# A change to a kernel

A Trainium2 kernel in Tile. Each change is traced through the code before it is run; then its result is given, and at the end why.

## The inputs

From the reference program:

~~~python
D_MODEL = 1024
BATCH = 1
SEQ = 256
DEPTH = 2
GRID_W = 64
CTX_LEN = 256
HEAD_DIM = 64
ROPE_BASE = 10000.0
Q_BLOCK = 128
NORM_EPS = 1e-6
LN_EPS = 1e-5
CONV_CH = D_MODEL // 2
CONV_WIDTH = 31
GQA_HEADS = (D_MODEL // 2) // HEAD_DIM
GQA_KV_HEADS = GQA_HEADS // 4
GQA_GROUP = GQA_HEADS // GQA_KV_HEADS
GQA_Q_W = GQA_HEADS * HEAD_DIM
GQA_KV_W = GQA_KV_HEADS * HEAD_DIM
EVEN_IN = 2 * CONV_CH + GQA_Q_W + 2 * GQA_KV_W
EVEN_MIX = CONV_CH + GQA_Q_W
DIFF_HEADS = D_MODEL // (2 * HEAD_DIM)
DIFF_V_DIM = 2 * HEAD_DIM
DIFF_QK_W = DIFF_HEADS * 2 * HEAD_DIM
ODD_IN = 3 * DIFF_QK_W
FFN_DIM = (7 * D_MODEL) // 2
N_EXPERTS = 8
TOP_K = 2
N_EVEN = (DEPTH + 1) // 2
N_ODD = DEPTH // 2
kernel_name = 'hybrid_conv_gqa_diffattn_moe_dit'
_drawn_inputs = setup_inputs
def setup_inputs(seed: int = 0) -> dict:
    key = jax.random.key(seed)
    ks = iter(jax.random.split(key, 32))
    f32 = jnp.float32
    D, F = D_MODEL, FFN_DIM
    def nrm(shape, scale):
        return jax.random.normal(next(ks), shape, f32) * scale
    def gain(shape):
        return 1.0 + nrm(shape, 0.02)
    return {
        'x': nrm((BATCH, SEQ, D), 1.0),
        'c': nrm((BATCH, D), 1.0),
        'ctx': nrm((BATCH, CTX_LEN, D), 1.0),
        'c_ctx': nrm((D,), 1.0),
        'ada_w': nrm((DEPTH, D, 6 * D), 0.5 * D ** -0.5),
        'ada_b': nrm((DEPTH, 6 * D), 0.02),
        'norm1_g': gain((DEPTH, D)),
        'norm2_g': gain((DEPTH, D)),
        'ev_w_in': nrm((N_EVEN, D, EVEN_IN), D ** -0.5),
        'ev_conv_w': nrm((N_EVEN, CONV_WIDTH, CONV_CH), CONV_WIDTH ** -0.5),
        'ev_ln_g': gain((N_EVEN, CONV_CH)),
        'ev_ln_b': nrm((N_EVEN, CONV_CH), 0.02),
        'ev_q_norm_g': gain((N_EVEN, HEAD_DIM)),
        'ev_k_norm_g': gain((N_EVEN, HEAD_DIM)),
        'ev_w_out': nrm((N_EVEN, EVEN_MIX, D), EVEN_MIX ** -0.5),
        'ev_ffn_wg': nrm((N_EVEN, D, F), D ** -0.5),
        'ev_ffn_wu': nrm((N_EVEN, D, F), D ** -0.5),
        'ev_ffn_wd': nrm((N_EVEN, F, D), F ** -0.5),
        'od_w_in': nrm((N_ODD, D, ODD_IN), D ** -0.5),
        'od_lam': nrm((N_ODD, 4, HEAD_DIM), 0.1),
        'od_subln_g': gain((N_ODD, DIFF_V_DIM)),
        'od_w_out': nrm((N_ODD, DIFF_HEADS * DIFF_V_DIM, D), (DIFF_HEADS * DIFF_V_DIM) ** -0.5),
        'od_router_w': nrm((N_ODD, D, N_EXPERTS), D ** -0.5),
        'od_moe_wg': nrm((N_ODD, N_EXPERTS, D, F), D ** -0.5),
        'od_moe_wu': nrm((N_ODD, N_EXPERTS, D, F), D ** -0.5),
        'od_moe_wd': nrm((N_ODD, N_EXPERTS, F, D), F ** -0.5),
        'final_norm_g': gain((D,)),
    }
def setup_inputs(seed=0):
    import zlib
    import numpy as np
    out = dict(_drawn_inputs(seed))
    spreads = {}
    factors = {'norm1_g': 5.401,
     'norm2_g': 3.923,
     'ev_ln_g': 8.0,
     'ev_ln_b': 8.0,
     'ev_q_norm_g': 8.0,
     'ev_k_norm_g': 8.0,
     'od_lam': 3.533,
     'od_subln_g': 8.0,
     'final_norm_g': 2.783}
    for name, (base, spread) in spreads.items():
        noise = np.random.default_rng([zlib.crc32(name.encode()), seed]).standard_normal(out[name].shape)
        drawn = base * np.exp(spread * noise) if base else spread * noise
        out[name] = __import__('jax').numpy.asarray(drawn.astype(out[name].dtype))
    for name, factor in factors.items():
        out[name] = (out[name] * factor).astype(out[name].dtype)
    return out
~~~

## The kernel

This version passes the check below. Parts that the changes do not touch are left out, as marked.

~~~python
import math
from contextlib import ExitStack
import numpy as np
import concourse.bass as bass
import concourse.tile as tile
from concourse import mybir
from concourse.masks import make_identity
F32 = mybir.dt.float32
F32R = mybir.dt.float32r
I32 = mybir.dt.int32
AF = mybir.ActivationFunctionType
OP = mybir.AluOpType
AX = mybir.AxisListType
D = 1024
F = 3584
NE = 8
LAM_INIT = 0.8 - 0.6 * float(np.exp(-0.3))
class Stream:
    def __init__(self, nc, pool, source, order, raw):
        self.nc, self.pool, self.source = nc, pool, source
        self.rawfree = list(raw)
        self.log = []
        self.order = order
        self.tiles, self.left, self.parts = {}, {}, {}
        self.free = [(f"whi{i}", f"wlo{i}") for i in range(4)]
        self.home = set(self.free)
        self.slot = {}
        self.pending = []
        if order is not None:
            self.dmas = list(dict.fromkeys(r[1] for r in order))
            self.splits = [r[1:] for r in order if r[0] == "s"]
            self.next_dma = self.next_split = 0
    def start(self):
        if self.order is not None:
            self.pump()
    def more(self, tags):
        self.free += tags
        self.home |= set(tags)
    def fewer(self, tags):
        self.home -= set(tags)
        self.free = [t for t in self.free if t in self.home]
    def more_raw(self, slots):
        self.rawfree += slots
        self.start()
    def load(self, key):
        t = self.rawfree.pop(0)
        src = self.source(key)
        self.nc.sync.dma_start(t.rearrange("p (a b) -> p a b", a=src.shape[1]), src)
        self.tiles[key] = t
        self.left[key] = 2
    def pump(self):
        while self.next_dma < len(self.dmas):
            if not self.rawfree:
                break
            self.load(self.dmas[self.next_dma])
            self.next_dma += 1
    def used(self, key, n=1):
        self.left[key] -= n
        if self.left[key] == 0:
            self.rawfree.append(self.tiles[key])
        if self.order is not None:
            self.pump()
    def raw(self, key):
        self.log.append(("n", key))
        if self.order is None and key not in self.tiles:
            self.load(key)
        assert key in self.tiles, key
        return self.tiles[key]
    def split(self, key, half):
        assert key in self.tiles, key
        assert self.free, key
        src = self.tiles[key][:, half * 1024:(half + 1) * 1024]
        tags = self.free.pop(0)
        hi = self.pool.tile([128, 1024], F32R, name="whi", tag=tags[0], bufs=1)
        lo = self.pool.tile([128, 1024], F32R, name="wlo", tag=tags[1], bufs=1)
        self.nc.scalar.copy(hi, src)
        self.parts[key, half] = (hi, lo)
        self.slot[key, half] = tags
        self.pending.append((key, src, hi, lo))
    def low(self):
        while self.pending:
            key, src, hi, lo = self.pending.pop(0)
            self.nc.vector.tensor_tensor(lo, src, hi.bitcast(F32), op=OP.subtract)
            self.used(key)
    def step(self, n=1):
        if self.order is None:
            return
        self.low()
        while n > 0 and self.free and self.next_split < len(self.splits):
            key, half = self.splits[self.next_split]
            if key not in self.tiles:
                return
            self.split(key, half)
            self.next_split += 1
            n -= 1
    def get(self, key, half):
        self.log.append(("s", key, half))
        if self.order is None:
            if key not in self.tiles:
                self.load(key)
            self.split(key, half)
            self.low()
        else:
            while (key, half) not in self.parts:
                k = self.splits[self.next_split]
                if k[0] not in self.tiles:
                    self.low()
                self.split(*k)
# ... lines 109 to 112 left out
    def done(self, key, *halves):
        for h in halves:
            self.parts.pop((key, h))
            tags = self.slot.pop((key, h))
            if tags in self.home:
                self.free.append(tags)
def build(nc, tc, a, out, order, dbg=None, stop=None):
    ctx = ExitStack()
    pool = ctx.enter_context(tc.tile_pool(name="sb", bufs=1))
    psum = ctx.enter_context(tc.tile_pool(name="ps", bufs=1, space=bass.MemoryType.PSUM))
    ctx.enter_context(tc.manual_schedule())
    def T(shape, name, dt=F32, tag=None, bufs=1):
        return pool.tile(shape, dt, name=name, tag=tag or name, bufs=bufs)
    PB = {"mm": 4, "tr": 2, "av": 1, "ad": 1}
    def PS(tag, shape=None):
        t = psum.tile([128, 512], F32, name=tag, tag=tag, bufs=PB[tag])
        return t
    def W(name="w", n=512):
        t = pool.tile([128, 640], F32, name=name, tag="w", bufs=3)
        return t[:, :n]
    def SM(n, name="sm", dt=F32):
        return pool.tile([128, n], dt, name=name, tag=f"sm{n}_{dt}", bufs=12)
    dump = (lambda n, t: dbg(n, t)) if dbg else (lambda n, t: None)
    mm = nc.tensor.matmul
    def mm3(o, L, R, first, last):
        mm(o, L[0], R[0], start=first, stop=False)
        mm(o, L[0], R[1], start=False, stop=False)
        mm(o, L[1], R[0], start=False, stop=last)
    def parts(hi, lo, src):
        nc.scalar.copy(hi, src)
        nc.vector.tensor_tensor(lo, src, hi.bitcast(F32), op=OP.subtract)
# ... lines 144 to 187 left out
    def load_x():
        x = [T([128, 1024], f"x{t}") for t in range(4)]
        for t in range(4):
            nc.sync.dma_start(x[t], a["x" if t < 2 else "ctx"][0, (t % 2) * 128:(t % 2) * 128 + 128])
        return x
    X = load_x()
# ... lines 194 to 199 left out
    def bc(src, n, name):
        t = T([128, n], name)
        dq(t, bass.AP(tensor=src.tensor, offset=src.offset, ap=[[0, 128], [1, n]]))
        return t
# ... lines 204 to 207 left out
    U = cst[:, 0:128]
# ... lines 209 to 215 left out
    def tr(o, i):
        nc.tensor.transpose(o, i, ident[:i.shape[0], :i.shape[0]])
# ... lines 218 to 228 left out
    nc.scalar.activation(s32.rearrange("p k s -> p s k"), p[:, 0:16].rearrange("p (s k) -> p s k", s=2), AF.Silu)
    nc.vector.tensor_copy(lnT, p[:, 16:24])
    nc.vector.tensor_copy(prmT, p[:, 128:256])
    nc.vector.tensor_copy(s4[:, :, 0:2], s32)
    nc.vector.tensor_tensor(s4[:, :, 2:4], s32, s4[:, :, 0:2].bitcast(F32), op=OP.subtract)
    cw = T([128, 4, 31], "cw")
    p = PS("tr")
    for j in range(4):
        tr(p[:, j * 128:j * 128 + 31], cwn[:, j * 128:(j + 1) * 128])
    nc.vector.tensor_copy(cw, p.rearrange("p (j w) -> p j w", j=4)[:, :, 0:31])
    mod = {}
    def ada(l, m, native):
        t = T([128, 8, 2], f"mod{l}{m}")
        for cb in range(4):
            key = ("ada", l, m * 4 + cb)
            if cb % 2 == 0:
                ps = PS("ad")
            o = ps[:, (cb % 2) * 256:(cb % 2) * 256 + 256]
            if native:
                r = ws.raw(key).rearrange("p (k n) -> p k n", k=8)
                for k in range(8):
                    mm(o[0:2], s32[:, k, :], r[:, k, :], start=k == 0, stop=k == 7)
                    if k == 3:
                        yield
                ws.used(key, 2)
            else:
                for h in range(2):
                    un = [x.rearrange("p (k n) -> p k n", k=4) for x in ws.get(key, h)]
                    for k in range(4):
                        for q in range(2):
                            mm(o, s4[:, h * 4 + k, :], un[q][:, k, :], start=h == 0 and k == 0 and q == 0,
                               stop=h == 1 and k == 3 and q == 1)
                    ws.done(key, h)
                    ws.step()
                    if h == 0:
                        yield
            if cb % 2 == 0:
                yield
                continue
            nr = 2 if native else 4
            row = W("row")
            nc.scalar.copy(row[0:nr], ps[0:nr])
            yield
            ps = PS("ad")
            for j in range(4):
                tr(ps[:, j * nr:(j + 1) * nr], row[0:nr, j * 128:(j + 1) * 128])
            j0 = (cb // 2) * 4
            b0 = l * 48 + m * 8 + j0
            bias = prmT[:, b0:b0 + 4].unsqueeze(2).to_broadcast([128, 4, 2])
            if native:
                nc.vector.tensor_tensor(t[:, j0:j0 + 4], ps[:, 0:8].rearrange("p (j s) -> p j s", j=4), bias, op=OP.add)
            else:
                nc.vector.tensor_reduce(t[:, j0:j0 + 4], ps[:, 0:16].rearrange("p (j h s) -> p j s h", j=4, h=2),
                                        op=OP.add, axis=AX.X)
                nc.vector.tensor_tensor(t[:, j0:j0 + 4], t[:, j0:j0 + 4], bias, op=OP.add)
            yield
        mod[l, m] = t
    def run(g, n=10 ** 9):
        for _ in range(n):
            try:
                next(g)
            except StopIteration:
                return False
        return True
    def norm_cols(l, which):
        g = prmT[:, 96 + 16 * which + 8 * l:96 + 16 * which + 8 * l + 8].unsqueeze(2).to_broadcast([128, 8, 2])
        A = T([128, 8, 2], f"nA{l}{which}")
        nc.vector.scalar_tensor_tensor(A, mod[l, 1 + 3 * which], 1.0, g, op0=OP.add, op1=OP.mult)
        return A, mod[l, 3 * which]
    def gates(l, m, ns, g):
        for s in range(ns):
            for h in range(2):
                p = PS("tr")
                for j in range(4):
                    c = mod[l, m][:, h * 4 + j, s:s + 1]
                    mm(p[:, j * 128:(j + 1) * 128], c.to_broadcast([128, 128]), ident, start=True, stop=True)
                nc.scalar.copy(g[s][:, h * 512:(h + 1) * 512], p)
                yield
    def powm(src, n, scale, eps):
        v = SM(n, "v")
        nc.vector.tensor_scalar(v, src, scale, eps, op0=OP.mult, op1=OP.add)
        r = SM(n, "r")
        nc.gpsimd.tensor_tensor(r, v, mhalf[:, :n], op=OP.pow)
        return r
    def rms_rows(ts, xn):
        for i, t in enumerate(ts):
            ss = SM(1, "ss")
            nc.scalar.activation(xn[i], X[t], AF.Square, accum_out=ss)
            r = powm(ss, 1, 1.0 / D, 1e-6)
            nc.vector.tensor_scalar(xn[i], X[t], r, None, op0=OP.mult)
            yield
    def xn_tiles(n):
        c = [T([128, 2, 1024], "xnA", tag="cA")] + ([T([128, 2, 1024], "xnB", tag="cB")] if n > 2 else [])
        return [c[i // 2][:, i % 2, :] for i in range(n)]
    def norm_T(xn, AB, hi, lo, dst=None):
        A, B = AB
        n = len(xn)
        prev = None
        for k in range(8):
            p = [PS("mm") for _ in range(n // 2)]
            for t in range(n):
                tr(p[t // 2][:, (t % 2) * 128:(t % 2) * 128 + 128], xn[t][:, k * 128:(k + 1) * 128])
            h = W("h", n * 128) if dst is None else dst[:, k]
            nc.scalar.activation(h[:, 0:256], p[0][:, 0:256], AF.Identity, scale=A[:, k, 0:1], bias=B[:, k, 0:1])
            if n > 2:
                nc.vector.tensor_scalar(h[:, 256:512], p[1][:, 0:256], A[:, k, 1:2], B[:, k, 1:2], op0=OP.mult,
                                        op1=OP.add)
            yield k, h
            if hi is not None:
                if prev is not None:
                    parts(hi[:, k - 1, :], lo[:, k - 1, :], prev)
                prev = h
        if hi is not None:
            parts(hi[:, 7, :], lo[:, 7, :], prev)
    def new_h(name):
        return (T([128, 8, 512], name + "hi", F32R, tag="hThi"), T([128, 8, 512], name + "lo", F32R, tag="hTlo"))
    xn = xn_tiles(4)
    run(ada(0, 1, False))
    a00, rr = ada(0, 0, False), rms_rows(range(4), xn)
    for i in range(100):
        more = run(a00, 2)
        if i >= 1:
            run(rr, 1)
        if not more:
            break
    run(rr)
    hT = new_h("hT")
    for _ in norm_T(xn, norm_cols(0, 0), *hT):
        ws.step()
    dump("hT0", hT[0].bitcast(F32))
    if stop == "norm1":
        ctx.close()
        return ws
    ypad = T([128, 4, 2, 286], "ypad", tag="cA")
    for j in range(4):
        nc.gpsimd.memset(ypad[:, j, :, 0:15], 0.0)
        nc.gpsimd.memset(ypad[:, j, :, 271:286], 0.0)
    def ag(col, banks):
        for i in range(4):
            un = [t.rearrange("p (k n) -> p k n", k=2) for t in ws.get(("win", col, i // 2), i % 2)]
            for kt in range(2):
                k = i * 2 + kt
                for j in range(4):
                    mm3(banks[j], [t[:, kt, j * 128:(j + 1) * 128] for t in un], [t[:, k, :] for t in hT],
                        k == 0, k == 7)
            ws.done(("win", col, i // 2), i % 2)
            ws.step()
    ba = [PS("mm") for _ in range(4)]
    ag(0, ba)
    for j in range(4):
        nc.scalar.copy(ypad[:, j, :, 15:271], ba[j].rearrange("p (s n) -> p s n", s=2))
    bg = [PS("tr"), PS("tr"), PS("av"), PS("ad")]
    ag(1, bg)
    for j in range(4):
        sg = W("sg")
        nc.scalar.activation(sg, bg[j], AF.Sigmoid)
        y = ypad[:, j, :, 15:271]
        nc.vector.tensor_tensor(y, y, sg.rearrange("p (s n) -> p s n", s=2), op=OP.mult)
    dump("ypad", ypad)
    cacc = T([128, 4, 2, 256], "cacc", tag="cB")
    NP = 20
    cpool = {}
    def conv_v():
        for j in range(4):
            nc.vector.tensor_scalar(cacc[:, j], ypad[:, j, :, 0:256], cw[:, j, 0:1], None, op0=OP.mult)
            yield
            for w in range(1, 31 - NP):
                nc.vector.scalar_tensor_tensor(cacc[:, j], ypad[:, j, :, w:w + 256], cw[:, j, w:w + 1], cacc[:, j],
                                               op0=OP.mult, op1=OP.add)
                yield
            while (j, "done") not in cpool:
                run(convp, 1)
            nc.vector.tensor_tensor(cacc[:, j], cacc[:, j], cpool[j].rearrange("p (s n) -> p s n", s=2), op=OP.add)
            yield
    def conv_p():
        todo = [(j, w) for j in range(4) for w in range(31 - NP, 31)]
        prod = {}
        def product(i):
            j, w = todo[i]
            first = w == 31 - NP
            o = pool.tile([128, 512], F32, name="cp", tag="ptlo" if first else "pthi", bufs=2)
            nc.scalar.activation(o.rearrange("p (s n) -> p s n", s=2), ypad[:, j, :, w:w + 256], AF.Copy,
                                 scale=cw[:, j, w:w + 1])
            if first:
                cpool[j] = o
            prod[i] = o
        product(0)
        for i, (j, w) in enumerate(todo):
            if i + 1 < len(todo):
                product(i + 1)
            if w > 31 - NP:
                nc.gpsimd.tensor_tensor(cpool[j], cpool[j], prod.pop(i), op=OP.add)
            if w == 30:
                cpool[j, "done"] = True
            yield
    convg, convp = conv_v(), conv_p()
    CG = T([128, 2, 2, 64], "CG")
    SG = T([128, 2, 2, 64], "SG")
    half = lambda ap, h: ap.rearrange("... (x h i) -> ... x h i", x=2, h=2)[..., h, :]
    for i, g in enumerate((gq, gk)):
        for t in range(2):
            nc.gpsimd.tensor_tensor(CG[:, i, t], ropc[:, 0, t], g, op=OP.mult)
            gv = g.rearrange("p (x h i) -> p x h i", x=2, h=2)
            sv = ropc[:, 1, t].rearrange("p (x h i) -> p x h i", x=2, h=2)
            ov = SG[:, i, t].rearrange("p (x h i) -> p x h i", x=2, h=2)
            for h in range(2):
                nc.gpsimd.tensor_tensor(ov[:, :, h, :], sv[:, :, h, :], gv[:, :, 1 - h, :], op=OP.mult)
    def rope(o, x, cos, sin, nh, tmp):
        x3 = x.rearrange("p (h d) -> p h d", d=64)
        o3 = o.rearrange("p (h d) -> p h d", d=64)
        t5 = tmp.rearrange("p (h x f i) -> p h x f i", h=nh, x=2, f=2)
        x5 = x.rearrange("p (h x f i) -> p h x f i", h=nh, x=2, f=2)
        s4_ = sin.rearrange("p (x f i) -> p x f i", x=2, f=2)
        for f in range(2):
            sb = s4_[:, :, f, :].unsqueeze(1).to_broadcast([128, nh, 2, 16])
            nc.vector.tensor_tensor(t5[:, :, :, f, :], x5[:, :, :, 1 - f, :], sb, op=OP.mult)
        nc.vector.tensor_tensor(o3, x3, cos.unsqueeze(1).to_broadcast([128, nh, 64]), op=OP.mult)
        nc.vector.tensor_tensor(o, o, tmp, op=OP.add)
    qT = [[T([128, 2, 512], f"q{q}{g}", F32R, tag=f"b{q * 2 + g}") for g in range(2)] for q in range(2)]
    kT = [T([128, 2, 512], f"k{q}", F32R, tag=f"b{4 + q}") for q in range(2)]
    vv = [T([128, 4, 2, 2, 64], f"v{q}", F32R, tag=f"b{6 + q}") for q in range(2)]
    bkv = [PS("tr"), PS("tr")]
    un = [[t.rearrange("p (k n) -> p k n", k=4) for t in ws.get(("win", 3, 0), h)] for h in range(2)]
    def kv_proj(t):
        o = bkv[t // 2][:, (t % 2) * 256:(t % 2) * 256 + 256]
        for k in range(8):
            mm3(o, [x[:, k, t * 128:(t + 1) * 128] for x in hT], [x[:, k % 4, :] for x in un[k // 4]], k == 0, k == 7)
    def heads(ap):
        return ap.rearrange("p (h d) -> p h d", d=64)
    def rope_or_gain(t, i, nh, src, r, dst, tmp):
        n = nh * 64
        xq = W("qn", n)
        nc.vector.tensor_tensor(heads(xq), heads(src), r.unsqueeze(2).to_broadcast([128, nh, 64]), op=OP.mult)
        if t < 2:
            rope(dst, xq, CG[:, i, t], SG[:, i, t], nh, tmp)
        else:
            nc.vector.tensor_tensor(heads(dst), heads(xq), (gq, gk)[i].unsqueeze(1).to_broadcast([128, nh, 64]),
                                    op=OP.mult)
    def kv_evac(t):
        kv = bkv[t // 2][:, (t % 2) * 256:(t % 2) * 256 + 256]
        w = pool.tile([128, 512], F32, name="kw", tag="p", bufs=4)
        nc.scalar.activation(w[:, 0:128], kv[:, 0:128], AF.Square)
        ss = SM(2)
        nc.vector.tensor_reduce(ss, heads(w[:, 0:128]), op=OP.add, axis=AX.X)
        r = powm(ss, 2, 1.0 / 64, 1e-6)
        vsrc = kv[:, 128:256].rearrange("p (g d) -> p g d", g=2).unsqueeze(2).to_broadcast([128, 2, 2, 64])
        parts(vv[0][:, t], vv[1][:, t], vsrc)
        rope_or_gain(t, 1, 2, kv[:, 0:128], r, w[:, 128:256], w[:, 0:128])
        kr = w[:, 256:512]
        nc.vector.tensor_copy(kr.rearrange("p (g u d) -> p g u d", g=2, u=2),
                              w[:, 128:256].rearrange("p (g d) -> p g d", g=2).unsqueeze(2).to_broadcast(
                                  [128, 2, 2, 64]))
        return kr
    def kv_T(t, kr, p):
        for j in range(2):
            tr(p[:, j * 128:(j + 1) * 128], kr[:, j * 128:(j + 1) * 128])
        parts(kT[0][:, :, t * 128:(t + 1) * 128], kT[1][:, :, t * 128:(t + 1) * 128],
              p[:, 0:256].rearrange("p (j n) -> p j n", j=2))
    def q_evac(t):
        sq = W("sq")
        nc.scalar.activation(sq, bq[t], AF.Square)
        ss = SM(8)
        nc.vector.tensor_reduce(ss, heads(sq), op=OP.add, axis=AX.X)
        r = powm(ss, 8, 1.0 / 64, 1e-6)
        qr = T([128, 512], "qr", tag=f"x{t}")
        rope_or_gain(t, 0, 8, bq[t], r, qr, sq)
        return qr
    def q_T(t, qr, p):
        for j in range(4):
            tr(p[:, j * 128:(j + 1) * 128], qr[:, j * 128:(j + 1) * 128])
        for g in range(2):
            parts(qT[0][g][:, :, t * 128:(t + 1) * 128], qT[1][g][:, :, t * 128:(t + 1) * 128],
                  p[:, g * 256:(g + 1) * 256].rearrange("p (j n) -> p j n", j=2))
    krs, qrs = {}, {}
    kv_proj(0)
# ... lines 504 to 515 left out
    for t in range(4):
# ... lines 517 to 520 left out
        if t < 2:
            for i in (2 * t, 2 * t + 1):
                kv_T(i, krs.pop(i), PS("av"))
        else:
            q_T(t - 2, qrs.pop(t - 2), PS("tr"))
        run(convp, 3)
    for i in range(4):
        ws.done(("win", 2, i // 2), i % 2)
    def q_last():
        qrs[3] = q_evac(3)
        yield
        q_T(2, qrs.pop(2), PS("tr"))
        yield
        yield
        yield
        q_T(3, qrs.pop(3), PS("tr"))
        yield
    qlast = q_last()
    cat = new_h("cat")
    st = {}
    fillers = [ada(0, 2, True), ada(0, 4, True), ada(0, 3, True), ada(0, 5, True)]
    def fill(n):
        while n > 0 and fillers:
            if run(fillers[0], 1):
                n -= 1
            else:
                fillers.pop(0)
    def row_max(sc):
        mx = SM(1, "mx")
        nc.vector.tensor_reduce(mx, sc, op=OP.max, axis=AX.X)
        nm = SM(1, "nm")
        nc.vector.tensor_scalar(nm, mx, -0.125, None, op0=OP.mult)
        return nm
    def row_exp(sc, nm):
        pt = pool.tile([128, 512], F32, name="p", tag="p", bufs=4)[:, :sc.shape[1]]
        sm = SM(1, "sum")
        nc.scalar.activation(pt, sc, AF.Exp, bias=nm, scale=0.125, accum_out=sm)
        return pt, sm
    units = [(t, h) for t in range(4) for h in range(8)]
    def ev_A(i):
        t, h = units[i]
        g, rs = h // 4, slice((h % 2) * 64, (h % 2) * 64 + 64)
        nk = 512 if t < 2 else 256
        sc = PS("mm")[:, :nk]
        q = [qT[q][g][rs, (h // 2) % 2, t * 128:(t + 1) * 128] for q in range(2)]
        k = [kT[q][rs, g, 512 - nk:512] for q in range(2)]
        mm3(sc, q, k, True, True)
        st[i] = (sc, row_max(sc))
    def ev_exp(i):
        st[i] = row_exp(*st[i])
    def ev_B(i):
        pt, sm = st[i]
        r = SM(1, "rc")
        nc.vector.reciprocal(r, sm)
        nc.vector.tensor_scalar(pt, pt, r, None, op0=OP.mult)
    def ev_C(i):
        pt, _ = st.pop(i)
        nk = pt.shape[1]
        p = PS("tr")
        for b in range(nk // 128):
            tr(p[:, b * 128:(b + 1) * 128], pt[:, b * 128:(b + 1) * 128])
        u, s = divmod(i, 2)
        if s == 0:
            st["t", u] = [T([128, 4, 256], f"pt{q}", F32R, tag=f"x{q * 2 + u % 2}") for q in range(2)]
        hi, lo = [x[:, 0:nk // 128, s * 128:(s + 1) * 128] for x in st["t", u]]
        src = p[:, :nk].rearrange("p (b n) -> p b n", n=128)
        nc.scalar.copy(hi, src)
        return lambda: nc.vector.tensor_tensor(lo, src, hi.bitcast(F32), op=OP.subtract)
    av = {}
    def ev_D(u):
        t, h = units[2 * u]
        j = h // 2
        hl = st.pop(("t", u))
        nb = 4 if t < 2 else 2
        if j % 2 == 0:
            av[0] = PS("av")
        o = av[0][:, (j % 2) * 256:(j % 2) * 256 + 256]
        g = j // 2
        for b in range(nb):
            mm3(o, [vv[q][:, 4 - nb + b, g].rearrange("p u d -> p (u d)") for q in range(2)],
                [x[:, b, :] for x in hl], b == 0, b == nb - 1)
        if j % 2 == 1:
            for s in range(2):
                rs = slice(s * 64, s * 64 + 64)
                src = av[0].rearrange("p (j s n) -> p s j n", j=2, s=2)[rs, s]
                parts(cat[0][rs, 4 + 2 * g:6 + 2 * g, t * 128:(t + 1) * 128],
                      cat[1][rs, 4 + 2 * g:6 + 2 * g, t * 128:(t + 1) * 128], src)
    yn = {}
    def conv_ln():
        yn[0] = T([128, 4, 512], "yn", tag="cA")
        for t in range(4):
            p = PS("tr")
            for j in range(4):
                tr(p[:, j * 128:(j + 1) * 128], cacc[:, j, t // 2, (t % 2) * 128:(t % 2) * 128 + 128])
            bs = SM(6, "bs")
            nc.vector.bn_stats(bs, p)
            mv = SM(2, "mv")
            nc.vector.bn_aggr(mv, bs)
            r = powm(mv[:, 1:2], 1, 1.0, 1e-5)
            nc.vector.tensor_scalar(yn[0][:, t], p, mv[:, 0:1], r, op0=OP.subtract, op1=OP.mult)
            yield
    def conv_silu():
        for j in range(4):
            p = PS("tr")
            for t in range(4):
                tr(p[:, t * 128:(t + 1) * 128], yn[0][:, t, j * 128:(j + 1) * 128])
            cs = W("cs")
            nc.scalar.activation(cs, p, AF.Silu, scale=lnT[:, j:j + 1], bias=lnT[:, 4 + j:5 + j])
            parts(cat[0][:, j, :], cat[1][:, j, :], cs)
            yield
    lng = conv_ln()
    n = len(units)
    for i in range(3):
        ev_A(i)
        ev_exp(i)
        run(qlast, 1)
        fill(1)
    ev_B(0)
    ev_B(1)
    for i in range(n + 2):
        if i + 3 < n:
            ev_A(i + 3)
        run(qlast, 1)
        low = ev_C(i) if i < n else None
        if i + 3 < n:
            ev_exp(i + 3)
        if i + 2 < n:
            ev_B(i + 2)
        ws.low()
        run(convg, 2)
        if low:
            low()
        run(convp, 3)
        if i >= 3 and i % 2 == 1:
            ev_D((i - 3) // 2)
        fill(1)
        if i >= 20:
            run(convg)
            run(lng, 1)
        ws.step()
    dump("qT", qT[0][0].bitcast(F32))
    dump("kT", kT[0].bitcast(F32))
    dump("cathi", cat[0].bitcast(F32))
    run(convg)
    run(lng)
    sil = conv_silu()
    def residual(t, c0, c1, ps, g, eng=None):
        tmp = pool.tile([128, 512], F32, name="tmp", tag="p", bufs=4)
        nc.vector.tensor_tensor(tmp, ps, g[t // 2][:, c0:c1], op=OP.mult)
        (eng or nc.gpsimd).tensor_tensor(X[t][:, c0:c1], X[t][:, c0:c1], tmp, op=OP.add)
    X[:] = load_x()
    g = [T([128, 1024], f"gate2{i}", tag=f"b{i}") for i in range(2)]
    gg = gates(0, 2, 2, g)
    run(sil, 1)
    rr = None
    for half_ in range(2):
        bo = [PS("mm") for _ in range(4)]
        for i, kk in enumerate((2, 3, 0, 1)):
            un = [t.rearrange("p (k n) -> p k n", k=2) for t in ws.get(("wout", 0, half_, kk // 2), kk % 2)]
            for t in range(4):
                for kt in range(2):
                    k = kk * 2 + kt
                    mm3(bo[t], [x[:, k, t * 128:(t + 1) * 128] for x in cat], [x[:, kt, :] for x in un],
                        i == 0 and kt == 0, i == 3 and kt == 1)
            ws.done(("wout", 0, half_, kk // 2), kk % 2)
            ws.step()
            run(sil, 2)
            if half_ == 0 and i >= 1:
                run(gg, 2)
        if half_:
            run(sil)
            xn = xn_tiles(4)
            rr = rms_rows(range(4), xn)
        for t in range(4):
            residual(t, half_ * 512, half_ * 512 + 512, bo[t], g, nc.vector if half_ else None)
            if half_:
                run(rr, 1)
    dump("cat", cat[0].bitcast(F32))
    for t in range(4):
        dump(f"x1_{t}", X[t])
    if stop == "mix0":
        ctx.close()
        return ws
    fill(10 ** 6)
    h2 = new_h("h2")
    for _ in norm_T(xn, norm_cols(0, 1), *h2):
        ws.step()
    g = [T([128, 1024], f"gate5{i}", tag=f"b{5 + 2 * i}") for i in range(2)]
    fillers += [ada(1, m, False) for m in (1, 0, 2)]
    gg = gates(0, 5, 2, g)
    extra = [("b4", "b6")]
    ws.more(extra)
    hid = {}
    def ffn_chunk(c):
        b = {}
        hi = lo = None
        if c < 14:
            hi = pool.tile([128, 2, 512], F32R, name="hidhi", tag=f"b{c % 2}", bufs=1)
            lo = pool.tile([128, 2, 512], F32R, name="hidlo", tag=f"b{2 + c % 2}", bufs=1)
            hid[c] = (hi, lo)
            sg = {}
            for kind in ("fg", "fu"):
                un = [[t.rearrange("p (k n) -> p k n", k=4) for t in ws.get((kind, c), h)] for h in range(2)]
                for j in range(2):
                    p = PS("mm")
                    for k in range(8):
                        mm3(p, [t[:, k % 4, j * 128:(j + 1) * 128] for t in un[k // 4]],
                            [t[:, k, :] for t in h2], k == 0, k == 7)
                    if j == 1:
                        ws.done((kind, c), 0, 1)
                    if kind == "fg":
                        sg[j] = pool.tile([128, 512], F32, name="silu", tag=("pthi", "ptlo")[j], bufs=2)
                        nc.scalar.activation(sg[j], p, AF.Silu)
                    else:
                        nc.vector.tensor_tensor(sg[j], p, sg[j], op=OP.mult)
                        parts(hi[:, j, :], lo[:, j, :], sg[j])
                    if c == 0:
                        run(gg, 1)
                    elif j == 0:
                        fill(1)
                    ws.step(1 + j)
        if c >= 1:
            hl = hid.pop(c - 1)
            un = [ws.get(("fd", c - 1), h) for h in range(2)]
            i = 0
            for t in range(4):
                for o in range(2):
                    p = PS(("tr", "tr", "av")[i % 3])
                    for f in range(2):
                        mm3(p, [x[:, f, t * 128:(t + 1) * 128] for x in hl],
                            [x[:, o * 512:(o + 1) * 512] for x in un[f]], f == 0, f == 1)
                    residual(t, o * 512, o * 512 + 512, p, g, nc.vector if c == 14 else None)
                    i += 1
                    if i in (2, 4):
                        ws.step()
                    if i == 6 and c % 2:
                        fill(1)
                if c == 14:
                    run(rr, 1)
            ws.done(("fd", c - 1), 0, 1)
            ws.step(2)
    for c in range(15):
        if c == 13:
            ws.fewer(extra)
        if c == 14:
            xn = xn_tiles(4)
            rr = rms_rows(range(4), xn)
        ffn_chunk(c)
    fill(10 ** 6)
    for t in range(4):
        dump(f"x2_{t}", X[t])
    if stop == "ffn0":
        ctx.close()
        return ws
    run(rr)
    fillers += [ada(1, m, True) for m in (4, 3)]
    fill(4)
    h3 = new_h("h3")
    for _ in norm_T(xn, norm_cols(1, 0), *h3):
        ws.step()
    lamb = W("lamb", 256)
    dq(lamb, bass.AP(tensor=a["od_lam"].tensor, offset=a["od_lam"].offset, ap=[[0, 128], [1, 256]]))
    lt = W("lt", 128)
    lr = SM(2, "lr")
    for i in range(2):
        nc.vector.tensor_tensor(lt[:, 64 * i:64 * i + 64], lamb[:, 128 * i:128 * i + 64],
                                lamb[:, 128 * i + 64:128 * i + 128], op=OP.mult)
    nc.vector.tensor_reduce(lr, lt.rearrange("p (i n) -> p i n", i=2), op=OP.add, axis=AX.X)
    le = SM(2, "le")
    nc.scalar.activation(le, lr, AF.Exp)
    nlam = T([128, 1], "nlam")
# ... lines 792 to 800 left out
    def late(age):
        while pend and pend[0][0] <= age:
            pend.pop(0)[1]()
    tick = [0]
    def proj1(g):
# ... lines 806 to 809 left out
        def turn(w, r, t0):
            p = PS("tr")
            for h in range(2):
                for i in range(2):
                    tr(p[:, h * 256 + i * 128:h * 256 + i * 128 + 128], r[:, i * 256 + h * 128:i * 256 + h * 128 + 128])
            pv = p.rearrange("p (h n) -> p h n", h=2)
            if w == 0:
                parts(q[0].rearrange("p (h n) -> p h n", h=2), q[1].rearrange("p (h n) -> p h n", h=2), pv)
            else:
                parts(k[0][:, :, t0 * 128:t0 * 128 + 256], k[1][:, :, t0 * 128:t0 * 128 + 256], pv)
# ... lines 820 to 848 left out
    def att1(g):
        q, k, v = kv1.pop(g)
        un = [(h, t, c) for t in range(2) for h in range(2) for c in range(2)]
        s1 = {}
        def softmax(sc):
            return row_exp(sc, row_max(sc))
        def A(i):
            h, t, c = un[i]
            rs = slice(c * 64, c * 64 + 64)
            sc = PS("mm")
            mm3(sc, [x[rs, h * 256 + t * 128:h * 256 + t * 128 + 128] for x in q], [x[rs, h, :] for x in k], True, True)
            s1[i] = softmax(sc)
        def B(i):
            p0, m0 = s1.pop(i)
            p1, m1 = s1.pop(i + 1)
            r = SM(2, "r01")
            nc.vector.reciprocal(r[:, 0:1], m0)
            nc.vector.reciprocal(r[:, 1:2], m1)
            nc.vector.tensor_tensor(r[:, 1:2], r[:, 1:2], nlam, op=OP.mult)
            nc.gpsimd.tensor_scalar(p0, p0, r[:, 0:1], 0.0, op0=OP.mult, op1=OP.add)
            nc.vector.scalar_tensor_tensor(p0, p1, r[:, 1:2], p0, op0=OP.mult, op1=OP.add)
            s1["a", i // 2] = p0
        def C(j):
            at = s1.pop(("a", j))
            p = PS("tr")
            for b in range(4):
                tr(p[:, b * 128:(b + 1) * 128], at[:, b * 128:(b + 1) * 128])
            hi = pool.tile([128, 512], F32R, name="pthi", tag="pthi", bufs=2)
            lo = pool.tile([128, 512], F32R, name="ptlo", tag="ptlo", bufs=2)
            parts(hi, lo, p)
            s1["t", j] = (hi, lo)
        ob = {}
        def Dd(j):
            h, t, _ = un[2 * j]
            hl = s1.pop(("t", j))
            if j == 0:
                ob[0] = PS("av")
            o = ob[0][:, j * 128:(j + 1) * 128]
            for b in range(4):
                mm3(o, [x[:, b * 128:(b + 1) * 128] for x in hl], [x[:, b, h * 128:(h + 1) * 128] for x in v],
                    b == 0, b == 3)
# ... lines 890 to 907 left out
        sq = W("osq")
        nc.scalar.activation(sq, ob[0], AF.Square)
        ss = SM(4, "oss")
        nc.vector.tensor_reduce(ss, sq.rearrange("p (j n) -> p j n", j=4), op=OP.add, axis=AX.X)
        r = powm(ss, 4, 1.0 / 128, 1e-6)
        on = W("on")
        for j in range(4):
# ... lines 915 to 928 left out
    def att_step(n):
        while n > 0 and atts:
            if run(atts[0], 1):
                n -= 1
            else:
                atts.pop(0)
    for g in range(4):
        atts.append(att1(g))
        if g < 3:
            pg = proj1(g + 1)
            i = 0
            while run(pg, 1):
                att_step(2 if i % 3 == 2 else 1)
                i += 1
    rawx = T([128, 2, 2048], "rawx", tag="hTlo")
    nc.gpsimd.memset(rawx[:, 0, 0:1], 0.0)
    ws.more_raw([rawx[:, i] for i in range(2)])
    while atts:
        att_step(1)
        fill(1)
# ... lines 949 to 953 left out
    for half_ in range(2):
# ... lines 955 to 964 left out
        if half_:
            xn = xn_tiles(2)
            rr = rms_rows(range(2), xn)
        for t in range(2):
            residual(t, half_ * 512, half_ * 512 + 512, bo[t], g, nc.vector if half_ else None)
            if half_:
                run(rr, 1)
    for t in range(2):
        dump(f"x3_{t}", X[t])
    if stop == "mix1":
        ctx.close()
        return ws
    run(rr)
    fillers += [ada(1, 5, True)]
    fill(2)
    AB = norm_cols(1, 1)
    lg = PS("av")
    ht = T([128, 8, 256], "ht", tag="cB")
    for k, h in norm_T(xn, AB, None, None, ht):
        pass
    nhl = T([128, 2, 2, 1024], "nhl", F32R, tag="hThi")
    for t in range(2):
        parts(nhl[:, 0, t], nhl[:, 1, t], xn[t])
    for t in range(2):
        for k in range(8):
            mm(lg[:, t * 8:t * 8 + 8], ht[:, k, t * 128:(t + 1) * 128], rw[:, k, :], start=k == 0, stop=k == 7)
    fill(4)
    L = T([128, 2, 8], "L")
    nc.vector.tensor_copy(L, lg[:, 0:16].rearrange("p (t e) -> p t e", t=2))
    revb = rev.unsqueeze(1).to_broadcast([128, 2, 8])
    def best(src, n):
        v = T([128, 2], f"v{n}")
        nc.vector.tensor_reduce(v, src, op=OP.max, axis=AX.X)
        e = T([128, 2, 8], f"eq{n}")
        nc.vector.tensor_tensor(e, src, v.unsqueeze(2).to_broadcast([128, 2, 8]), op=OP.is_equal)
        nc.vector.tensor_tensor(e, e, revb, op=OP.mult)
        m = T([128, 2], f"mr{n}")
        nc.vector.tensor_reduce(m, e, op=OP.max, axis=AX.X)
        nc.vector.tensor_tensor(e, revb, m.unsqueeze(2).to_broadcast([128, 2, 8]), op=OP.is_equal)
        return v, e
# ... lines 1005 to 1021 left out
    ones = pool.tile([128, 512], F32, name="ones", tag="p", bufs=4)[:, 0:128]
    nc.vector.memset(ones, 1.0)
    nc.vector.tensor_tensor(mask, o1, o2, op=OP.add)
    pp = PS("av")
    mm(pp[:, 0:8], U, mask[:, 0], start=True, stop=True)
    mm(pp[:, 8:16], ones, mask[:, 0], start=True, stop=False)
    mm(pp[:, 8:16], U, mask[:, 1], start=False, stop=True)
    mm(pp[:, 16:24], ones, mask[:, 0], start=True, stop=False)
    mm(pp[:, 16:24], ones, mask[:, 1], start=False, stop=True)
    pos = T([128, 2, 8], "pos")
    nc.vector.tensor_copy(pos, pp[:, 0:16].rearrange("p (t e) -> p t e", t=2))
# ... lines 1033 to 1040 left out
    def one_hot(poscol, maskcol, tag):
        S = T([128, 2, 128], "S", F32R, tag=tag)
        for t in range(2):
            nc.vector.tensor_scalar(S[:, t], iota, poscol(t), maskcol(t), op0=OP.is_equal, op1=OP.mult)
        return S
    def back(S, PT):
        p = PS("tr")
        for t in range(2):
            tr(p[:, t * 128:(t + 1) * 128], S[:, t].bitcast(F32))
        nc.vector.tensor_copy(PT, p[:, 0:256])
    def rows_of(S, q, hh):
        p = PS("tr")
        for k in range(4):
            o = p[:, k * 128:(k + 1) * 128]
            sl = slice((q * 4 + k) * 128, (q * 4 + k) * 128 + 128)
            for i, x in enumerate((nhl[:, 0], nhl[:, 1])):
                for t in range(2):
                    mm(o, x[:, t, sl], S[:, t], start=i == 0 and t == 0, stop=i == 1 and t == 1)
        for k in range(4):
            kk = q * 4 + k
            nc.scalar.activation(hh[:, k], p[:, k * 128:(k + 1) * 128], AF.Identity, scale=AB[0][:, kk, 0:1],
                                 bias=AB[1][:, kk, 0:1])
    xg, PTs = {}, {}
    PTb = T([128, 2, 256], "PTb", F32R, tag="b7")
    def gather(e):
        S = one_hot(lambda t: pos[:, t, e:e + 1], lambda t: mask[:, t, e:e + 1], ("CG", "SG")[e % 2])
# ... lines 1067 to 1101 left out
    def moe_t(i, sg):
        p = PS("tr")
        for f in range(4):
            tr(p[:, f * 128:(f + 1) * 128], sg[:, f * 128:(f + 1) * 128])
        hl = [hFp[:, i % 2, q] for q in range(2)]
        parts(hl[0], hl[1], p)
        hF[i] = hl
    def moe_down(i):
        e, c = steps[i]
        if c == 0:
            acc[e] = (PS("av"), PS("ad"))
        hl = hF.pop(i)
        for f in range(4):
            un = ws.get(("d", e, c, f // 2), f % 2)
            for o in range(2):
                mm3(acc[e][o], [x[:, f * 128:(f + 1) * 128] for x in hl], [x[:, o * 512:(o + 1) * 512] for x in un],
                    c == 0 and f == 0, c == 6 and f == 3)
            ws.done(("d", e, c, f // 2), f % 2)
            ws.step()
# ... lines 1121 to 1128 left out
    def combine(hl, PT, col, first):
        for t in range(2):
            for o in range(2):
                p = PS("tr")
                for q in range(2):
                    mm(p, PT[:, t * 128:(t + 1) * 128], hl[q][:, o * 512:(o + 1) * 512], start=q == 0, stop=q == 1)
                y = ya[t][:, o * 512:(o + 1) * 512]
                if first:
                    nc.vector.tensor_scalar(y, p, col(t), None, op0=OP.mult)
                else:
                    nc.vector.scalar_tensor_tensor(y, p, col(t), y, op0=OP.mult, op1=OP.add)
                yield
# ... lines 1141 to 1144 left out
    def side():
        while jobs and not run(jobs[0], 1):
            jobs.pop(0)
    n = len(steps)
    for i in range(n + 1):
        if i < n:
            e, c = steps[i]
            if c == 1 and e > 0:
                jobs.append(combine(outp.pop(e - 1), PTs.pop(e - 1), lambda t, e=e: comb[:, t, e - 1:e], e == 1))
            if c == 3 and e + 1 < NE:
                jobs.append(gather(e + 1))
            sg = moe_up(i)
# ... lines 1157 to 1160 left out
    e = NE - 1
    run(combine(outp.pop(e), PTs.pop(e), lambda t: comb[:, t, e:e + 1], False))
    cnt = nc.values_load(cint[0:1, 0:1], min_val=0, max_val=256)
    ecol = T([128, 1], "ecol")
    nc.vector.memset(ecol, 0.0)
    with tc.If(cnt > 128):
        with tc.For_i(0, NE, 1) as ei:
# ... lines 1168 to 1177 left out
            S = one_hot(lambda t: cols["pos"][:, t:t + 1], lambda t: cols["mask"][:, t:t + 1], "CG")
            PT = PTb[:, 0]
# ... lines 1180 to 1184 left out
            def wsrc(name, r0, r1, c0, c1):
                w = a[name][0]
                return w[bass.ds(ei, 1), r0:r1, c0:c1].rearrange("o (k p) n -> p (o k) n", p=128)
            rot = [0]
            def rawt(name, r0, r1, c0, c1):
                s = wsrc(name, r0, r1, c0, c1)
                t = raws[rot[0] % 5]
                rot[0] += 1
                v = t.rearrange("p (k n) -> p k n", k=s.shape[1])
                nc.sync.dma_start(v, s)
                return v
            for c in range(7):
                b = []
                for nm in ("od_moe_wg", "od_moe_wu"):
                    p = PS("mm")
                    b.append(p)
                    for q in range(2):
                        w = rawt(nm, q * 512, q * 512 + 512, c * 512, c * 512 + 512)
                        for k in range(4):
                            mm(p, hh[:, q * 4 + k], w[:, k, :], start=q == 0 and k == 0, stop=q == 1 and k == 3)
                sg = W("sg3")
                nc.scalar.activation(sg, b[0], AF.Silu)
# ... lines 1207 to 1212 left out
                for q in range(2):
                    w = rawt("od_moe_wd", c * 512 + q * 256, c * 512 + q * 256 + 256, 0, 1024)
                    for f in range(2):
                        ff = q * 2 + f
                        for o in range(2):
                            mm(ac[o], hf[:, ff * 128:(ff + 1) * 128], w[:, f, o * 512:(o + 1) * 512],
                               start=c == 0 and ff == 0, stop=c == 6 and ff == 3)
            hi = T([128, 1024], "ohi", F32R, tag="b4")
            lo = T([128, 1024], "olo", F32R, tag="b5")
# ... lines 1222 to 1231 left out
    for t in range(2):
        nc.vector.tensor_tensor(ya[t], ya[t], g[0], op=OP.mult)
        nc.vector.tensor_tensor(X[t], X[t], ya[t], op=OP.add)
        ss = SM(1, "fss")
        nc.scalar.activation(ya[t], X[t], AF.Square, accum_out=ss)
        r = powm(ss, 1, 1.0 / D, 1e-6)
        nc.vector.scalar_tensor_tensor(ya[t], X[t], r, fg, op0=OP.mult, op1=OP.mult)
        nc.sync.dma_start(out[0, t * 128:(t + 1) * 128], ya[t])
    ctx.close()
    return ws
_INS = ['x', 'c', 'ctx', 'c_ctx', 'ada_w', 'ada_b', 'norm1_g', 'norm2_g', 'ev_w_in', 'ev_conv_w', 'ev_ln_g',
        'ev_ln_b', 'ev_q_norm_g', 'ev_k_norm_g', 'ev_w_out', 'ev_ffn_wg', 'ev_ffn_wu', 'ev_ffn_wd', 'od_w_in',
        'od_lam', 'od_subln_g', 'od_w_out', 'od_router_w', 'od_moe_wg', 'od_moe_wu', 'od_moe_wd', 'final_norm_g']
def constants():
# ... lines 1246 to 1255 left out
    C = np.stack([cos, cos], 2).reshape(256, 64)
    S = np.stack([-sin, sin], 2).reshape(256, 64)
    rope = np.stack([C, S], 0).reshape(2, 2, 128, 64).transpose(2, 0, 1, 3)
    return {"cst": cst, "rope": np.ascontiguousarray(rope, dtype=np.float32)}
def make(arrays, order, dbg=None, stop=None):
    import concourse.bacc as bacc
    nc = bacc.Bacc("TRN2", target_bir_lowering=False, num_devices=1)
    aps = {n: nc.dram_tensor(f"in_{n}_dram", v.shape, mybir.dt.from_np(v.dtype), kind="ExternalInput").ap()
           for n, v in arrays.items()}
    out = nc.dram_tensor("out_0_dram", (1, 256, 1024), F32, kind="ExternalOutput").ap()
    with tile.TileContext(nc) as tc:
        ws = build(nc, tc, aps, out, order, (lambda n, t: dbg(nc, n, t)) if dbg else None, stop)
    return nc, ws.log
def kernel(**inputs):
    from concourse.bass_utils import run_bass_kernel_spmd
    arrays = {n: np.ascontiguousarray(inputs[n]) for n in _INS}
    arrays.update(constants())
    _, order = make(arrays, None)
    nc, _ = make(arrays, order)
    r = run_bass_kernel_spmd(nc, [{f"in_{n}_dram": v for n, v in arrays.items()}], core_ids=[0])
    return r.results[0]["out_0_dram"]
~~~

## The check

Each version is built for the chip and then run in the instruction-level simulator with its race detector on. The run must end, and the outputs must be finite and agree with the reference within bounds. A version can fail by a data race, a semaphore race, a deadlock, NaN or inf, wrong values, a read of memory that it has not written, or a refusal by the build. The simulator fills memory that was never written with NaN and refuses most reads of bytes that still belong to an earlier tile. Tile gives a tile its slot at its first write; tiles of one tag take their slots in the order in which the code first writes them, while other ready work may be reordered; a deadlock over slots is found when the kernel is built.

## Change 1, to the kernel above

~~~diff
--- before.py
+++ after.py
@@ -311,11 +311,16 @@
         nc.gpsimd.tensor_tensor(r, v, mhalf[:, :n], op=OP.pow)
         return r
     def rms_rows(ts, xn):
-        for i, t in enumerate(ts):
-            ss = SM(1, "ss")
-            nc.scalar.activation(xn[i], X[t], AF.Square, accum_out=ss)
-            r = powm(ss, 1, 1.0 / D, 1e-6)
-            nc.vector.tensor_scalar(xn[i], X[t], r, None, op0=OP.mult)
+        ss, rs = {}, {}
+        n = len(ts)
+        for i in range(n + 2):
+            if i < n:
+                ss[i] = SM(1, "ss")
+                nc.scalar.activation(xn[i], X[ts[i]], AF.Square, accum_out=ss[i])
+            if 1 <= i <= n:
+                rs[i - 1] = powm(ss.pop(i - 1), 1, 1.0 / D, 1e-6)
+            if i >= 2:
+                nc.vector.tensor_scalar(xn[i - 2], X[ts[i - 2]], rs.pop(i - 2), None, op0=OP.mult)
             yield
     def xn_tiles(n):
         c = [T([128, 2, 1024], "xnA", tag="cA")] + ([T([128, 2, 1024], "xnB", tag="cB")] if n > 2 else [])
@@ -386,7 +391,7 @@
         nc.vector.tensor_tensor(y, y, sg.rearrange("p (s n) -> p s n", s=2), op=OP.mult)
     dump("ypad", ypad)
     cacc = T([128, 4, 2, 256], "cacc", tag="cB")
-    NP = 20
+    NP = 16
     cpool = {}
     def conv_v():
         for j in range(4):
@@ -399,6 +404,7 @@
             while (j, "done") not in cpool:
                 run(convp, 1)
             nc.vector.tensor_tensor(cacc[:, j], cacc[:, j], cpool[j].rearrange("p (s n) -> p s n", s=2), op=OP.add)
+            cpool[j, "added"] = True
             yield
     def conv_p():
         todo = [(j, w) for j in range(4) for w in range(31 - NP, 31)]
@@ -415,6 +421,8 @@
         product(0)
         for i, (j, w) in enumerate(todo):
             if i + 1 < len(todo):
+                while todo[i + 1][1] == 31 - NP and todo[i + 1][0] >= 2 and (todo[i + 1][0] - 2, "added") not in cpool:
+                    yield
                 product(i + 1)
             if w > 31 - NP:
                 nc.gpsimd.tensor_tensor(cpool[j], cpool[j], prod.pop(i), op=OP.add)
@@ -654,7 +662,7 @@
         if i >= 3 and i % 2 == 1:
             ev_D((i - 3) // 2)
         fill(1)
-        if i >= 20:
+        if i >= 24:
             run(convg)
             run(lng, 1)
         ws.step()
@@ -701,6 +709,7 @@
     if stop == "mix0":
         ctx.close()
         return ws
+    run(rr)
     fill(10 ** 6)
     h2 = new_h("h2")
     for _ in norm_T(xn, norm_cols(0, 1), *h2):
~~~

### Trace

1. Hunks in order.
- Hunk 1: `rms_rows` becomes a three-stage pipeline of n + 2 yields; touches `xn` (tags cA, cB), `X`, tag `sm1` (12 slots; `ss`, `v`, `r`).
- Hunk 2: `NP` 20 to 16; VectorE takes taps 0..14, ScalarE and GpSimd taps 15..30; tags `ptlo`, `pthi` (2 slots each).
- Hunk 3: the Python flag `cpool[j, "added"]`, no instruction.
- Hunk 4: `conv_p` yields before the first product of group j >= 2 until group j - 2 is added.
- Hunk 5: draining `convg` and stepping `lng` starts at i = 24; tag cA (`yn`), PSUM tag `tr`.
- Hunk 6: `run(rr)` before `fill(10 ** 6)` and `norm_T` of layer 0.

2. Hunk 1, values. For n = 4: trip 0 squares X[0]; trip 1 squares X[1] and takes `powm` of ss[0]; trip 2 squares X[2], `powm` ss[1], scales xn[0]; trip 3 squares X[3], `powm` ss[2], scales xn[1]; trip 4 `powm` ss[3], scales xn[2]; trip 5 scales xn[3]. Each `pop` finds its key. `len(range(4))` is legal. At most ss, v, r of two or three rows are live, against 12 slots of `sm1`. Engines and operands are unchanged, all in SBUF.

3. Does a row get squared before its residual? After `wout`, half_ = 1: `residual(t, 512, 1024, ...)` then `run(rr, 1)`. Trip t squares X[t] after residual t is traced and scales X[t - 2], already final. In `ffn_chunk(14)` both `o` residuals of t come before `run(rr, 1)`. Same for n = 2 in layer 1. The reads follow the writes in trace order, and Tile draws the dependencies from it.

4. Is every `rr` drained before `xn` is read? Four call sites.
- First: `run(rr)` follows the `a00` loop, before `norm_T`. `run` on a finished generator returns False.
- After mix0: four steps leave trips 4 and 5; the new `run(rr)` of hunk 6 traces them before `norm_T(xn, norm_cols(0, 1), *h2)`.
- After ffn0: `run(rr)` stands before `norm_T(xn, norm_cols(1, 0), *h3)`.
- After mix1: two steps of four; `run(rr)` stands before `norm_T(xn, AB, None, None, ht)`.
No consumer meets a merely squared `xn`. No printed line writes X between the partial steps and these drains.

5. Do `ss[3]` and `rs[2]` survive until the drain? Between the last `run(rr, 1)` and `run(rr)` at mix0 only `dump` calls lie, no-ops without `dbg`. At ffn0 lie `ws.done`, `ws.step(2)` and `fill(10 ** 6)`; `ada` takes W and `PS("ad")` tiles, no `SM(1)`. The `sm1` ring does not wrap onto them.

6. Hunk 2, taps. `conv_v`: tap 0, then `range(1, 15)`, taps 1..14. `todo`: w = 15..30. Together 0..30 once each. Largest slice 30:286 of a 286 row. `first` is w == 15; `w > 15` adds the other 15 into `cpool[j]`. Index i = 16j + (w - 15), 64 entries. `conv_v` yields 1 + 14 + 1 = 16 times per j.

7. `pthi` ring. Trip i traces product(i + 1), then the add of prod i. Product i + 1 takes the slot of the non-first product two back, whose add was traced on an earlier trip. Across a group edge: trip 15 makes product 16 in `ptlo`; trip 16 makes product 17 in the slot of product 14, added on trip 14. Two slots suffice.

8. `ptlo` ring and hunk 4. cpool[2] takes the slot of cpool[0], freed by `conv_v`'s final add for j = 0. The guard at i = 31 (todo[32] = (2, 15)) holds product 32 until (0, "added") is set, which follows that add in trace order; at i = 47 it needs (1, "added"). So the ScalarE write into the reused slot is always traced after the VectorE read that frees it.

9. Can the two generators spin for ever at trace time? `conv_v` spins on `(j, "done")` calling `run(convp, 1)`.
- j = 0: done at i = 15; before it only product 16 with group 1, where `>= 2` is false.
- j = 1: done at i = 31, after the guard on (0, "added"); `conv_v` set that flag before reaching j = 1.
- j = 2: done at i = 47, guard (1, "added"), set earlier.
- j = 3: done at i = 63, where `i + 1 < len(todo)` is false.
`convp` never calls `convg`, and outer calls `run(convp, 3)` are bounded. No infinite loop and no re-entry.

10. Timeline. Before the main loop the printed `run(convp, 3)` runs four times, 12 steps; lines 504 to 520 are left out and may add more, which the guard caps at i = 31. In the loop `convg` takes 2 steps per trip: the add for j = 0 is step 16, trip 7; j = 1 step 32, trip 15; j = 2 step 48, trip 23. `convp` from 12 steps reaches i = 31 near trip 6, idles to trip 7, reaches i = 47 near trip 12, idles to trip 15, and finishes its 16 further trips near trip 20. At trip 24 `run(convg)` traces the rest of j = 3, (3, "done") already set.

11. Hunk 5. `yn` in tag cA has one slot shared with `ypad`. On trip 24 `run(convg)` precedes `run(lng, 1)`, and its last add requires (3, "done"), so every product and tap that reads `ypad` is traced before the first write of `yn[0][:, 0]`. The transposes read `cacc[:, j]` after all four adds. The loop runs to i = 33; `lng` needs trips 24..27, and `run(lng)` follows regardless. `conv_silu` starts after that.

12. PSUM `tr` neighbours of `conv_ln`. Per trip `ev_C` takes one `tr` tile, read by `scalar.copy` and by `low()`, both traced before `run(lng, 1)` takes the second. The next trip's `ev_C` reuses the slot whose readers are already traced. `conv_ln`'s tile is read by `bn_stats` and `tensor_scalar` in the same step. Trips 24..27 all have i < 32, so `ev_C` is active and two slots alternate cleanly.

13. Queue cycle? VectorE's add for j waits on GpSimd adds and ScalarE products traced earlier; guarded ScalarE products wait on a VectorE add traced earlier; `powm` on GpSimd waits on an earlier VectorE op. With every wait pointing backwards in trace order, the printed lines form no cycle. The later `silu` tiles in `pthi` and `ptlo` come after cpool[2] and cpool[3] are read. No tile grows, so space is unchanged.

14. Weight stream. `order` comes from a first `make` with the same code; the changed hunks call no `ws.get` or `ws.raw`, and `fill(1)` and `ws.step()` per trip are unchanged. The tail of `get` is left out.

15. Weighing. No fault was found on the printed lines. The riskiest new access is `norm_T`'s transpose of xn[2] and xn[3] after mix0, whose scaling is now deferred; the added `run(rr)` closes it. Next is the reuse of a `ptlo` slot by product 32, closed by the `"added"` guard. A slot deadlock through the omitted lines 504 to 520 remains a small possibility. The version is expected to pass.

Verdict before the run: it passes the check (chance of passing: 88 in 100).

### Result

The version passed the check.

## Why change 1 passed

A near version deadlocked:

~~~text
DeadlockException: Deadlock detected!
Tile cp_1553 (needed by I-1554, InstActivation from kernel.py::415) is waiting for a slot of tag 'ptlo' of pool 'sb' (bufs=2); all of that tag's slots are held by cp_1015, cp_1329.
If the tiles on a line above must be live at the same time, raise bufs= for their tag or give some of them another tag.
  line 1279, in kernel: _, order = make(arrays, None)
  line 1272, in make: with tile.TileContext(nc) as tc:
~~~

From that version to this one:

~~~diff
--- before.py
+++ after.py
@@ -405,4 +405,5 @@
                 run(convp, 1)
             nc.vector.tensor_tensor(cacc[:, j], cacc[:, j], cpool[j].rearrange("p (s n) -> p s n", s=2), op=OP.add)
+            cpool[j, "added"] = True
             yield
     def conv_p():
@@ -421,4 +422,6 @@
         for i, (j, w) in enumerate(todo):
             if i + 1 < len(todo):
+                while todo[i + 1][1] == 31 - NP and todo[i + 1][0] >= 2 and (todo[i + 1][0] - 2, "added") not in cpool:
+                    yield
                 product(i + 1)
             if w > 31 - NP:
~~~

The tightest place was tag `ptlo` (`bufs=2`), which holds each group's accumulator `cpool[j]` until `conv_v`'s closing add reads it. The rule comes from the code and the message: group j's first product needs the slot of group j − 2, which that group's add frees; with every engine's order fixed by `tc.manual_schedule()`, that add must not wait on work behind the product, and tracing it first ensures that.

The counts below start from the 12 printed `convp` steps; left-out lines may add more.
- With `NP = 20`, pacing alone protected the passing kernel. The j = 0 add is `convg` step 12, on trip 5, and product 40 comes on trip 9.
- With `NP = 16`, the add slips to step 16, on trip 7, while an unguarded product 32 comes on trip 6.

The near version, without the guard, deadlocked at build: `cp_1553` waited for a `ptlo` slot held by `cp_1015` and `cp_1329`, likely groups 2, 0 and 1. The message names only this wait; it does not show what kept the freeing add from running first. That build gave no program, so nothing reached a chip.

The line `while ... (todo[i + 1][0] - 2, "added") not in cpool: yield` holds products 32 and 48 until `cpool[j, "added"] = True` has followed the add. It cannot spin for ever, because `conv_v` sets that flag for j − 1 before it waits on `(j, "done")`.

The trace in hindsight. Steps 8 and 9 decided it: the guard puts products 32 and 48 after the adds that free their slots, and the generators cannot spin.

Step 10's "16 further trips" counts i = 48..63; i = 47 itself is still to run after the idling, so 17 steps remain. The finish on trip 20 stands.

Step 15 ranked the `ptlo` reuse second. The near run shows that it deadlocks without the guard; no run without the added `run(rr)` is shown.

Step 10 rested on left-out lines for `convp`'s starting count, and step 14 on the left-out tail of `get`. The result settles step 15's doubt about a slot deadlock through the omitted lines: the build found none.

To carry over. When a change shifts work between two interleaved generators that share a tag with few slots, recount the trip on which each reused slot is first written and the trip on which its last reader is traced. Check that an added guard both enforces that order and cannot leave the two generators waiting on each other.
